# A change to a kernel

A Trainium2 kernel in Tile for eight cores. Each change is traced through the code before it is run; then its result is given, and at the end why.

## The inputs

From the reference program:

~~~python
D_MODEL = 2048
BATCH = 1
SEQ = 256
DEPTH = 1
GRID_W = 64
CTX_LEN = 256
EPS = 1e-6
POOL_GROUPS = 4
POOL_WINDOWS = (2, 4, 8, 16)
POOL_W = D_MODEL // 2
POOL_GC = POOL_W // POOL_GROUPS
POOL_OUT = D_MODEL // POOL_GROUPS
FOUR_GROUPS = 4
FOUR_W = D_MODEL // 2
FOUR_GC = FOUR_W // FOUR_GROUPS
D_SSD = D_MODEL
HEAD_DIM = 64
SSD_HEADS = D_SSD // HEAD_DIM
SSD_GROUPS = 4
HEADS_PER_GROUP = SSD_HEADS // SSD_GROUPS
D_STATE = 128
CONV_W = 5
CHUNK = 128
D_FF = ((8 * D_MODEL // 3 + 255) // 256) * 256
XBC = D_SSD + 2 * SSD_GROUPS * D_STATE
SSD_IN = XBC + 2 * SSD_HEADS
Z_OFF = SSD_IN
POOL_OFF = Z_OFF + D_SSD
FOUR_OFF = POOL_OFF + POOL_W
GATE_OFF = FOUR_OFF + FOUR_W
N_IN = GATE_OFF + 3 * D_MODEL
kernel_name = "hybrid_pool_fourier_ssd_prefix_dit"
_drawn_inputs = setup_float32
def setup_float32(seed: int = 0) -> dict:
    key = jax.random.key(0)
    ks = jax.random.split(key, 26)
    f32 = jnp.float32
    nrm = lambda k, shape, s: jax.random.normal(k, shape, f32) * s
    dt0 = jnp.exp(jax.random.uniform(ks[12], (DEPTH, 2, SSD_HEADS), f32, math.log(1e-3), math.log(1e-1)))
    return {
        "x": nrm(ks[0], (BATCH, SEQ, D_MODEL), 1.0),
        "c": nrm(ks[1], (BATCH, D_MODEL), 1.0),
        "ctx": nrm(ks[2], (BATCH, CTX_LEN, D_MODEL), 1.0),
        "c_ctx": nrm(ks[3], (D_MODEL,), 1.0),
        "w_ada": nrm(ks[4], (DEPTH, D_MODEL, 6 * D_MODEL), 0.5 * D_MODEL ** -0.5),
        "b_ada": nrm(ks[5], (DEPTH, 6 * D_MODEL), 0.01),
        "norm_mix_w": 1.0 + nrm(ks[6], (DEPTH, D_MODEL), 0.05),
        "norm_ffn_w": 1.0 + nrm(ks[7], (DEPTH, D_MODEL), 0.05),
        "w_in": nrm(ks[8], (DEPTH, D_MODEL, N_IN), D_MODEL ** -0.5),
        "conv_w": nrm(ks[9], (DEPTH, CONV_W, XBC), CONV_W ** -0.5),
        "conv_b": nrm(ks[10], (DEPTH, XBC), 0.01),
        "a_log": jnp.log(jax.random.uniform(ks[11], (DEPTH, 2, SSD_HEADS), f32, 1.0, 16.0)),
        "dt_bias": dt0 + jnp.log(-jnp.expm1(-dt0)),
        "d_skip": 1.0 + nrm(ks[13], (DEPTH, SSD_HEADS), 0.1),
        "ssd_norm_w": 1.0 + nrm(ks[14], (DEPTH, D_SSD), 0.05),
        "w_ssd_out": nrm(ks[15], (DEPTH, D_SSD, D_MODEL), D_SSD ** -0.5),
        "w_pool": nrm(ks[16], (DEPTH, POOL_GROUPS, POOL_GC, POOL_OUT), POOL_GC ** -0.5),
        "pool_scale": 1.0 + nrm(ks[17], (DEPTH, D_MODEL), 0.05),
        "w_fourier": nrm(ks[18], (DEPTH, FOUR_W, D_MODEL), FOUR_W ** -0.5),
        "w_out": nrm(ks[19], (DEPTH, D_MODEL, D_MODEL), D_MODEL ** -0.5),
        "w_ffn_gate": nrm(ks[20], (DEPTH, D_MODEL, D_FF), D_MODEL ** -0.5),
        "w_ffn_up": nrm(ks[21], (DEPTH, D_MODEL, D_FF), D_MODEL ** -0.5),
        "w_ffn_down": nrm(ks[22], (DEPTH, D_FF, D_MODEL), D_FF ** -0.5),
        "final_norm_w": 1.0 + nrm(ks[23], (D_MODEL,), 0.05),
    }
def setup_float32(seed=0):
    import zlib
    import numpy as np
    out = dict(_drawn_inputs(seed))
    spreads = {}
    factors = {'ctx': 5.477,
     'c_ctx': 5.234,
     'b_ada': 4.558,
     'norm_mix_w': 3.438,
     'norm_ffn_w': 3.723,
     'conv_b': 59.61,
     'd_skip': 200.0,
     'ssd_norm_w': 23.834,
     'pool_scale': 6.794}
    for name, (base, spread) in spreads.items():
        noise = np.random.default_rng([zlib.crc32(name.encode()), seed]).standard_normal(out[name].shape)
        drawn = base * np.exp(spread * noise) if base else spread * noise
        out[name] = __import__('jax').numpy.asarray(drawn.astype(out[name].dtype))
    for name, factor in factors.items():
        out[name] = (out[name] * factor).astype(out[name].dtype)
    return out
def setup_inputs():
    return {k: jnp.asarray(v).astype(jnp.bfloat16) for k, v in setup_float32(0).items()}
~~~

## The kernel

This version passes the check below. Parts that the changes do not touch are left out, as marked.

~~~python
import numpy as np
import ml_dtypes
from concourse import mybir
import concourse.bass as bass
BF = mybir.dt.bfloat16
F32 = mybir.dt.float32
ACT = mybir.ActivationFunctionType
ALU = mybir.AluOpType
ET = mybir.EngineType
RG = [list(range(8))]
EPS = 1e-6
CORE = ("core_a", "core_b", "hbm")
# ... lines 13 to 21 left out
def _box(n, w):
# ... lines 23 to 25 left out
    m = np.zeros((n, n))
    for r in range(n):
        m[r, lo[r]:hi[r]] = 1.0 / (hi[r] - lo[r])
    return m
def _constants():
    b16 = ml_dtypes.bfloat16
# ... lines 32 to 38 stand in the diff
    cc = np.zeros((8, 128, 2, 512), b16)
    for r in range(8):
        if r % 2 == 0:
            k1, k2, c1, c2 = C, S, C, -S
        else:
            w = (2, 4, 8, 16)[r // 2]
            k1 = (np.kron(_box(4, w), _box(64, w)) - np.eye(256)).T
            k2, c1, c2 = np.zeros((256, 256)), np.eye(256), np.zeros((256, 256))
        kc[r] = np.concatenate([k1, k2], axis=1).reshape(2, 128, 512).transpose(1, 0, 2)
        cc[r] = np.concatenate([c1, c2], axis=1).reshape(2, 128, 512).transpose(1, 0, 2)
    selc = np.zeros((128, 8), np.float32)
# ... lines 50 to 53 left out
def bc(ap, axis, shape):
    return ap.unsqueeze(axis).to_broadcast(shape)
def kernel(tc, ins, outs):
    nc = tc.nc
    PE, V, A, G = nc.tensor, nc.vector, nc.scalar, nc.gpsimd
    out = outs[0]
    tri_c, id_c, kc_c, cc_c, selc_c = [nc.inline_tensor(c, name=n) for c, n in zip(_constants(), ("k_tri", "k_id", "k_kc", "k_cc", "k_selc"))]
    pid = nc.sync.partition_id()
    pidA = nc.scalar.partition_id()
    grp = pid // 2
    grpP = nc.tensor.partition_id() // 2
    loads = []
    held = []
    def after(later, earlier, why):
        tc.add_manual_dep(later.ins, earlier.ins.name, mybir.DependencyInfo(mybir.DependencyClass.Sync, mybir.DependencyReason.DATA), reason=why)
# ... lines 69 to 76 left out
    with tc.tile_pool(name="big", bufs=1) as big, tc.tile_pool(name="sm", bufs=1) as sm, \
            tc.tile_pool(name="ps", bufs=8, space=bass.MemoryType.PSUM) as pp, \
            tc.manual_schedule(engines={ET.PE, ET.SP, ET.DVE, ET.Activation, ET.Pool}):
        def B(name, shape, off, dt=BF):
            return big.tile(shape, dt, name=name, offset=off)
        def T(name, shape, dt=BF, tag=None):
            return sm.tile(shape, dt, name=name, tag=tag or name)
        def PS(name, shape, dt=F32):
            return pp.tile(shape, dt, name=name, tag="bank")
        def mm(o, l, r, start=False, stop=False):
            return PE.matmul(o, l, r, start=start, stop=stop, skip_group_check=True)
        w1 = B("w1", [128, 16, 512], 0)
        wz = B("wz", [128, 16, 256], 16384)
# ... lines 90 to 95 left out
        xraw = B("xraw", [128, 2, 2048], 107520)
        craw = B("craw", [128, 2, 2048], 115712)
        xnT = B("xnT", [128, 16, 512], 123904)
        ada1 = B("ada1", [128, 16, 512], 140288)
        rows = T("rows", [48, 128])
        rowsA = T("rowsA", [16, 128])
        V.memset(rows[:], 0.0)
        cv = T("cv", [128, 2, 16])
        nc.scalar.dma_start(out=cv[:, 0, :], in_=ins["c"][0].rearrange("(p k) -> p k", p=128))
# ... lines 105 to 110 stand in the diff
        nc.scalar.dma_start(out=rowsA[12:14, :], in_=ins["norm_mix_w"][0][bass.ds(pidA * 256, 256)].rearrange("(j p) -> j p", p=128))
        nc.scalar.dma_start(out=rowsA[14:16, :], in_=ins["norm_ffn_w"][0][bass.ds(pidA * 256, 256)].rearrange("(j p) -> j p", p=128))
        small = []
        def ld(out, in_):
            small.append((out, in_))
        def rowld(r0, vec, off, n):
# ... lines 117 to 140 stand in the diff
            load(o, i)
            for _ in range(n):
                if small:
                    a, b = small.pop(0)
                    nc.sync.dma_start(out=a, in_=b)
        kp = lambda ap: ap.rearrange("(k p) n -> p k n", p=128)
        pk = lambda ap: ap.rearrange("(p k) n -> p k n", p=128)
        win = kp(ins["w_in"][0])
        wada = pk(ins["w_ada"][0])
        for tt in range(2):
# ... lines 151 to 160 stand in the diff
        V.memset(ones_m[:], 1.0)
        neghalf = T("neghalf", [128, 2], F32)
        G.memset(neghalf[:], -0.5)
        e8 = T("e8", [128, 8], F32)
        G.memset(e8[:], float(np.e))
        class Exchange:
# ... lines 167 to 171 left out
            def send(self, dst, src, pattern="R p f -> S p R f", how="repeat"):
                sem = self.cc.sems[self.n]
                self.n += 1
                self.open.append((sem, self.cc.remote_dma_broadcast_einops(dst, src, remote_sem=sem, **{how: pattern}), dst))
            def wait(self, n=1):
                for _ in range(n):
                    sem, inc, dst = self.open.pop(0)
                    self.cc.wait_inc(sem, inc, acquire=[dst])
            def close(self):
                self.cm.__exit__(None, None, None)
        def hilo(dst, src):
            V.tensor_copy(dst[:, 0:2], src)
            return V.tensor_tensor(dst[:, 2:4], src, dst[:, 0:2], ALU.subtract)
        adag = T("adag", [128, 8, 8], F32)
# ... lines 186 to 204 stand in the diff
                for kk in range(2):
                    for tt in range(2):
# ... lines 207 to 219 stand in the diff
        V.tensor_copy(colsA[:], colpA[:])
        bada_col = lambda ch: colsA[:, 0:12].rearrange("p (j c) -> p c j", c=6)[:, ch, :]
        rnorm(1, xraw, 1)
        adav = T("adav", [128, 2, 4], F32)
        sc_t = T("sc_t", [128, 2, 2], F32)
        for ch in (1, 0):
            ap1 = PS("ap1", [128, 2, 2])
            for j in range(2):
                for k in range(16):
                    mm(ap1[:, j, :], ada1[:, k, ch * 256 + j * 128:ch * 256 + (j + 1) * 128], cs[:, k, :], start=(j == 0 and k == 0), stop=(k == 15))
            for j in range(2):
                if ch == 1:
# ... lines 232 to 251 stand in the diff
        for h in range(2):
            load(wpf[:, 8 * h:8 * h + 8, :], win[:, 8 * h:8 * h + 8, bass.ds(grp * 256 - (pid % 2) * 1024 + 6208, 256)])
        hT = B("hT", [128, 16, 512], 140288)
        def modulate(c0, v, plan):
            for k in range(16):
                o, i, a, b = hT[:, k, c0:c0 + 256], xnT[:, k, c0:c0 + 256], adat(k, v), adat(k, v + 1)
# ... lines 258 to 261 left out
                    {"V": V, "G": G}[e].tensor_scalar(o, i, a, b, ALU.mult, ALU.add)
        modulate(0, 0, "VVG")
        uT = T("uT", [128, 4, 260])
        uTc = T("uTc", [128, 3, 260])
# ... lines 266 to 268 left out
        def proj(uo, c0, cts):
            n = len(cts)
            p_ = PS("pj", [128, 2, 256])
            for k in range(16):
                for i, ct in enumerate(cts):
                    mm(p_[:, i, :], w1[:, k, ct * 128:(ct + 1) * 128], hT[:, k, c0:c0 + 256], start=(i == 0 and k == 0), stop=(k == 15))
            A.copy(uo[:, cts[0]:cts[0] + n, 2:258], p_[:, 0:n, :])
        dtp = PS("dtp", [128, 4, 8])
        def dtproj(tts):
# ... lines 278 to 307 stand in the diff
        ada2 = []
        def load_wg(i):
            wgs.append(B("wg%d" % i, [128, 16, 256], 57344 + 8192 * i))
            for h in range(2):
                load(wgs[i][:, 8 * h:8 * h + 8, :], win[:, 8 * h:8 * h + 8, bass.ds(pid * 256 + 7232 + 2048 * i, 256)])
# ... lines 313 to 322 left out
        load(wpool[:], ins["w_pool"][0][bass.ds(grp, 1), :, bass.ds((pid % 2) * 256, 256)].rearrange("o (c p) e -> p (o c) e", p=128))
        load(wfour[:], kp(ins["w_fourier"][0]))
        for h in range(2):
            load(wssd[:, 8 * h:8 * h + 8, :], kp(ins["w_ssd_out"][0])[:, 8 * h:8 * h + 8, :])
        load_ada2(2)
        for h in range(2):
# ... lines 329 to 352 stand in the diff
        V.scalar_tensor_tensor(tmp8[:], dtv[:], -1.0, dtv[:], ALU.mult, ALU.min)
        A.activation(tmp8[:], tmp8[:], ACT.Exp)
        A.activation(tmp8[:], tmp8[:], ACT.Ln, bias=1.0)
        V.scalar_tensor_tensor(dtv[:], dtv[:], 0.0, tmp8[:], ALU.max, ALU.add)
        da2 = T("da2", [128, 2, 128], F32)
        G.memset(da2[:], 0.0)
        dac = T("dac", [128, 2, 8], F32)
        for tt in range(2):
# ... lines 361 to 368 left out
        for st in range(2):
            G.tensor_tensor(q4(xk, st), q4(xs, st), bc(brd[:, 16:20], 2, [128, 4, 64]), ALU.mult)
            for d in range(2):
# ... lines 372 to 377 stand in the diff
        mm(rp[64:128, :], da2[:, 1, 64:128], tri[:, 128:384], start=True)
        mm(rp[64:128, 0:128], da2[:, 0, 64:128], tri[:, 256:384], stop=True)
        R = T("R", [128, 256])
        V.tensor_copy(R[:], rp[:])
        V.tensor_tensor(R[32:64, :], rp[32:64, :], R[32:64, :], ALU.subtract)
        V.tensor_tensor(R[96:128, :], rp[96:128, :], R[96:128, :], ALU.subtract)
        cd = PS("cd", [128, 2, 8])
        onesf = tri[:, 128:256]
        mm(cd[:, 0, 0:4], tri[:, 256:384], dac[:, 0, 0:4], start=True)
        mm(cd[:, 0, 0:4], onesf, dac[:, 1, 0:4], stop=True)
        mm(cd[:, 1, 0:4], tri[:, 256:384], dac[:, 1, 0:4], stop=True)
        mm(cd[:, 0, 4:8], tri[:, 0:128], dac[:, 0, 4:8], stop=True)
        mm(cd[:, 1, 4:8], onesf, dac[:, 0, 4:8])
# ... lines 391 to 412 stand in the diff
        nA = T("nA", [128, 2, 8], F32)
        V.tensor_scalar(nA[:], asp[:], -1.0, None, ALU.mult)
        eA = B("eA", [128, 8, 256], 95232)
# ... lines 416 to 422 left out
        db1 = B("db1", [128, 4, 256], 115712, F32)
        CBf0 = T("CBf0", [128, 256])
        CBf1 = T("CBf1", [128, 128])
# ... lines 426 to 431 stand in the diff
                for i in range(2):
                    hd = 4 * d + 2 * hh + i
                    mm(bp[:, i, :], sel[:, hd, :], R[:], start=(i == 0), stop=True)
                for i in range(2):
# ... lines 436 to 440 left out
                    else:
                        V.tensor_scalar(db0[:, h, :], bp[:, i, 0:128], nA[:, 0, hd:hd + 1], 0.0, ALU.add, ALU.min)
                        V.tensor_scalar(db1[:, h, :], bp[:, i, :], nA[:, 1, hd:hd + 1], 0.0, ALU.add, ALU.min)
                A.activation(eA[:, 4 * d + 2 * hh:4 * d + 2 * hh + 2, :], bp[:], ACT.Exp)
                if d == 0 and hh == 0:
                    V.tensor_tensor(wdec[:], wdec[:], dtv[:, 2:4, :], ALU.mult)
                    for dd in range(2):
                        for st in range(2):
# ... lines 449 to 456 stand in the diff
        V.tensor_tensor(CBb1[:], cbp[:, 1, :], tri[:, 128:384], ALU.mult)
        for E_, CB, n in ((Ef0, CBf0, 256), (Ef1, CBf1, 128), (Eb0, CBb0, 128), (Eb1, CBb1, 256)):
            V.tensor_tensor(E_[:], E_[:], bc(CB[:], 1, [128, 4, n]), ALU.mult)
        V.tensor_tensor(eA[:], eA[:], bc(BC[:, 1, :], 1, [128, 8, 256]), ALU.mult)
        Y0 = B("Y0", [128, 8, 260], 107520)
        Y1 = B("Y1", [128, 8, 256], 107520 + 4160)
        Fg = B("Fg", [128, 8, 2, 256], 115840)
        Bg = T("Bg", [128, 8, 2])
# ... lines 465 to 474 stand in the diff
        uf = B("uf", [128, 2, 256], 129024)
        p_ = PS("pf", [128, 2, 256])
        for tt in range(2):
            for k in range(16):
                mm(p_[:, tt, :], hT[:, k, tt * 128:(tt + 1) * 128], wpf[:, k, :], start=(tt == 0 and k == 0), stop=(k == 15))
        A.copy(uf[:], p_[:])
# ... lines 481 to 487 left out
        def gates(i):
            p_ = PS("gt", [128, 2, 256])
# ... lines 490 to 495 left out
        first = True
        for pr in range(2):
            for st in range(2):
                mm(yp[:, pr, st * 128:(st + 1) * 128], xk[:, st, pr * 128:(pr + 1) * 128], ident[:], start=first)
                first = False
        for pr in range(2):
            for i in range(2):
# ... lines 503 to 505 left out
                mm(o, xd[0][:, 0, hc], Ef0[:, h, :])
                mm(o[:, 128:256], xd[0][:, 1, hc], Ef1[:, h, :])
                mm(o[:, 0:128], xd[1][:, 0, hc], Eb0[:, h, :])
# ... lines 509 to 528 stand in the diff
                mm(ssp[:, tt:tt + 1], sq[:, j, tt * 128:(tt + 1) * 128], ones_c[:], start=(tt == 0 and j == 0), stop=(j == 1))
        hilo(y0[:, 256:260], ssp[:])
        xb.send(Y0[:], y0[:])
        xb.send(Y1[:], y1[:])
        fp = PS("fp", [128, 2, 256])
        for o in range(2):
            for ct in range(2):
                for i in range(2):
                    mm(fp[:, o, :], cc_[:, ct, i * 256 + o * 128:i * 256 + (o + 1) * 128], gf[:, ct, i * 256:(i + 1) * 256], start=(o == 0 and ct == 0 and i == 0), stop=(ct == 1 and i == 1))
# ... lines 538 to 558 stand in the diff
        V.tensor_scalar(ssg[:], ssg[:], 0.25 / 512, EPS, ALU.mult, ALU.add)
        G.tensor_tensor(ssg[:].rearrange("p g t -> p (g t)"), ssg[:].rearrange("p g t -> p (g t)"), neghalf[:, 0:1].to_broadcast([128, 8]), ALU.pow)
        xb.wait(2)
        xb.close()
        dg8 = T("dg8", [128, 8, 128])
        V.tensor_tensor(dg8[:], bc(ident[:], 1, [128, 8, 128]), bc(ssg[:].rearrange("p g t -> p (g t)"), 2, [128, 8, 128]), ALU.mult)
        gates(2)
        rb = T("rb", [128, 4, 256], tag="cs4")
        for i in range(2):
            p_ = PS("rbp", [128, 2, 256])
            mm(p_[:].rearrange("p a b -> p (a b)"), ones_m[:], dg8[:, 4 * i:4 * i + 4, :].rearrange("p a b -> p (a b)"), start=True, stop=True)
            A.copy(rb[:, 2 * i:2 * i + 2, :], p_[:])
        ppl = PS("ypl", [128, 2, 256])
        for j in range(2):
            for ct in range(2):
                mm(ppl[:, j, :], wpool[:, ct, j * 128:(j + 1) * 128], Fg[:, bass.ds(grpP * 2 + 1, 1), ct, :].rearrange("p o t -> p (o t)"), start=(j == 0 and ct == 0), stop=(ct == 1))
        pfo = PS("yfo", [128, 2, 256])
        for j in range(2):
            for r in range(8):
# ... lines 578 to 584 stand in the diff
            V.tensor_tensor(yn[:, 2 * g:2 * g + 2, 1, :], Y1[:, 2 * g:2 * g + 2, :], bc(rb[:, g, :], 1, [128, 2, 256]), ALU.mult)
        V.scalar_tensor_tensor(ypl[:], th[:, 0], 1.0, ypl[:], ALU.add, ALU.mult)
        yfo = T("yfo_s", [128, 2, 256], F32)
        V.scalar_tensor_tensor(yfo[:], th[:, 1], 1.0, pfo[:], ALU.add, ALU.mult)
        V.tensor_tensor(ypl[:], ypl[:], yfo[:], ALU.add)
        gus = [B("gu%d" % q, [128, 4, 1408], 11264 * q) for q in range(4)]
# ... lines 591 to 601 left out
        D0 = B("D0", [128, 8, 256], 124032)
        D1 = B("D1", [128, 8, 260], 128128)
# ... lines 604 to 607 left out
        for j in range(2):
            for k in range(16):
                mm(ysp[j][:], wssd[:, k, j * 128:(j + 1) * 128], yn[:, k // 2, k % 2, :], start=(k == 0), stop=(k == 15))
            V.scalar_tensor_tensor(m32s[:, j, :], th[:, 2, j, :], 1.0, ysp[j][:], ALU.add, ALU.mult)
            held[:] = [V.tensor_tensor(mb[:, j, :], m32s[:, j, :], ypl[:, j, :], ALU.add)]
            xcd.send(C_[j][:], mb[:, j, :])
        xcd.wait(2)
        wdn = B("wdn", [128, 6, 2048], 45056)
# ... lines 616 to 621 stand in the diff
        for j in range(2):
            for tt in range(2):
                PE.transpose(xTp[:, j, tt * 128:(tt + 1) * 128], xown[:, tt, j * 128:(j + 1) * 128], ident[:])
        xT = T("xT", [128, 2, 256])
        A.copy(xT[:], xTp[:])
        bfp = PS("bfp", [128, 11])
        def bias_part(ms):
            for m in ms:
                for k in range(16):
                    mm(bfp[:, m:m + 1], gu(k, m), Bg[:, k // 2, k % 2:k % 2 + 1], start=(m == 0 and k == 0), stop=(k == 15))
# ... lines 632 to 636 left out
        xn32 = T("xn32", [128, 2, 256], F32, tag="dg")
        xhi = T("xhi", [128, 2, 256], tag="xc")
        xlo = T("xlo", [128, 2, 256], tag="xs")
        sq2 = T("sq2", [128, 2, 256], tag="sz")
        s0 = T("s0", [128, 256])
        s1 = T("s1", [128, 260])
        for j in range(2):
            V.scalar_tensor_tensor(xn32[:, j, :], olp[j][:], gm[:, j:j + 1], xT[:, j, :], ALU.mult, ALU.add)
            V.tensor_scalar((s0, s1)[j][:, 0:256], xn32[:, j, :], Af[:, j:j + 1], None, ALU.mult)
# ... lines 646 to 651 stand in the diff
                mm(ssp2[:, tt:tt + 1], sq2[:, j, tt * 128:(tt + 1) * 128], ones_c[:], start=(tt == 0 and j == 0), stop=(j == 1))
        held[:] = [hilo(s1[:, 256:260], ssp2[:])]
        xcd.send(D1[:], s1[:])
        xcd.wait(2)
        xcd.close()
        for q in range(3, 5):
# ... lines 658 to 680 stand in the diff
        G.tensor_tensor(sst[:], sst[:], neghalf[:], ALU.pow)
        dgr = T("dgr", [128, 2, 128])
        V.tensor_tensor(dgr[:], bc(ident[:], 1, [128, 2, 128]), bc(sst[:], 2, [128, 2, 128]), ALU.mult)
        rb2p = PS("rb2p", [128, 256])
# ... lines 685 to 692 stand in the diff
        for q in (5, 0, 1, 2, 3, 4):
            g_, u_, s_ = gsc[q % 2], usc[q % 2], sil[q % 2]
# ... lines 695 to 701 left out
            else:
                V.tensor_tensor(g_[:], acc[ga][:, gb, :], rb2[:], ALU.mult)
                A.activation(s_[0:64, :], g_[0:64, :], ACT.Silu, bias=bfs[0:64, 5:6])
                V.tensor_scalar(u_[64:128, :], g_[64:128, :], bfs[64:128, 5:6], None, ALU.add)
                V.tensor_copy(u_[0:64, :], u_[64:128, :])
                V.tensor_tensor(hid[0:64, 5, :], u_[0:64, :], s_[0:64, :], ALU.mult)
        def down(part, jj, s2, tt, qs, p_, first, nj):
            for i in range(2):
# ... lines 710 to 717 stand in the diff
        part1 = [B("part1%d" % j, [128, 8, 1, 128], 144576 + 2048 * j) for j in range(2)]
        E0 = B("E0", [128, 8, 2, 128], 132288)
        E1 = [B("E1%d" % j, [128, 8, 1, 128], 136384 + 2048 * j) for j in range(2)]
        pre = [PS("dn", [128, 2, 2, 128]) for _ in range(2)]
        for s2 in range(2):
            down(part0, 0, s2, 0, (5, 0, 1, 2, 3), pre[s2], True, 2)
        for s2 in range(4):
            if s2 < 2:
                p_ = pre[s2]
                down(part0, 0, s2, 0, (4,), p_, False, 2)
            else:
                p_ = PS("dn", [128, 2, 2, 128])
                down(part0, 0, s2, 0, (5, 0, 1, 2, 3, 4), p_, True, 2)
            evac(s2, part0, p_, s2)
# ... lines 732 to 764 stand in the diff
            rf = T("rf%d" % tt, [128, 1], F32)
            V.tensor_reduce(rf[:], F_[:, :, 256:258], axis=mybir.AxisListType.XY, op=ALU.add)
            V.tensor_scalar(rf[:], rf[:], 1.0 / 2048, EPS, ALU.mult, ALU.add)
            G.tensor_tensor(rf[:], rf[:], neghalf[:, 0:1], ALU.pow)
            o_ = B("o%d" % tt, [128, 8, 256], 115840 + 4096 * tt)
            for h in range(2):
                a = 4 * h
# ... lines 772 to 781 stand in the diff
~~~

## The check

Each version is built for the chip and then run in the instruction-level simulator with its race detector on. The run must end, and the outputs must be finite and agree with the reference within bounds. A version can fail by a data race, a semaphore race, a deadlock, NaN or inf, wrong values, a read of memory that it has not written, or a refusal by the build. The simulator fills memory that was never written with NaN and refuses most reads of bytes that still belong to an earlier tile. Tile gives a tile its slot at its first write; tiles of one tag take their slots in the order in which the code first writes them, while other ready work may be reordered; a deadlock over slots is found when the kernel is built.

## Change 1, to the kernel above

~~~diff
--- before.py
+++ after.py
@@ -32,7 +32,7 @@
     t = np.arange(128)
     U = (t[:, None] <= t[None, :]).astype(np.float32)
     L = (t[:, None] >= t[None, :]).astype(np.float32)
-    tri = np.concatenate([U, np.ones((128, 128), np.float32), L, np.eye(128, dtype=np.float32)], axis=1)
+    tri = np.concatenate([U, np.ones((128, 128), np.float32), L], axis=1).astype(b16)
     a = 2 * np.pi * np.outer(np.arange(256), np.arange(256)) / 256
     C, S = np.cos(a) / 16, np.sin(a) / 16
     kc = np.zeros((8, 128, 2, 512), b16)
@@ -105,6 +105,10 @@
         nc.scalar.dma_start(out=cv[:, 1, :], in_=ins["c_ctx"].rearrange("(p k) -> p k", p=128))
         ident = T("ident", [128, 128])
         nc.scalar.dma_start(out=ident[:], in_=id_c[:])
+        ones_c = T("ones_c", [128, 1])
+        V.memset(ones_c[:], 1.0)
+        warm = T("warm", [128, 1])
+        A.activation(warm[:], ones_c[:], ACT.Silu)
         bada = ins["b_ada"][0].rearrange("(c n) -> c n", c=6)
         for j in range(2):
             nc.scalar.dma_start(out=rowsA[6 * j:6 * j + 6, :], in_=bada[:, bass.ds(pidA * 256 + j * 128, 128)])
@@ -117,24 +121,26 @@
             ld(rows[r0:r0 + n, :], vec[bass.ds(off, n * 128)].rearrange("(j p) -> j p", p=128))
         brow = T("brow", [1, 288])
         V.memset(brow[0:1, 16:32], 0.0)
+        cbrow = T("cbrow", [1, 384])
         for ct in range(4):
             off = pid * 256 + ct * 128 if ct < 2 else 2048 + (ct - 2) * 512 + grp * 128
             ld(rows[16 + 5 * ct:21 + 5 * ct, :], ins["conv_w"][0][:, bass.ds(off, 128)])
             if ct >= 2:
                 rowld(36 + ct, ins["conv_b"][0], off, 1)
-        rowld(40, ins["ssd_norm_w"][0], pid * 256, 2)
-        rowld(42, ins["pool_scale"][0], pid * 256, 2)
+        ld(cbrow[0:1, 0:256], ins["conv_b"][0][bass.ds(pid * 256, 256)].unsqueeze(0))
+        ld(cbrow[0:1, 256:384], ins["conv_b"][0][bass.ds(2048 + grp * 128, 128)].unsqueeze(0))
         for i, n in enumerate(("dt_bias", "a_log")):
             ld(brow[0:1, 8 * i:8 * i + 8], ins[n][0][:, bass.ds(pid * 4, 4)].unsqueeze(0))
         ld(brow[0:1, 16:20], ins["d_skip"][0][bass.ds(pid * 4, 4)].unsqueeze(0))
         ld(brow[0:1, 32:288], ins["final_norm_w"][bass.ds(pid * 256, 256)].unsqueeze(0))
-        cbrow = T("cbrow", [1, 384])
-        ld(cbrow[0:1, 0:256], ins["conv_b"][0][bass.ds(pid * 256, 256)].unsqueeze(0))
-        ld(cbrow[0:1, 256:384], ins["conv_b"][0][bass.ds(2048 + grp * 128, 128)].unsqueeze(0))
+        rows2 = T("rows2", [4, 128])
+        ld(rows2[0:2, :], ins["ssd_norm_w"][0][bass.ds(pid * 256, 256)].rearrange("(j p) -> j p", p=128))
+        ld(rows2[2:4, :], ins["pool_scale"][0][bass.ds(pid * 256, 256)].rearrange("(j p) -> j p", p=128))
         selc = T("selc", [128, 8])
         ld(selc[:], selc_c[:])
-        tri = T("tri", [128, 512], F32)
-        ld(tri[:], tri_c[:])
+        trib = T("trib", [128, 384])
+        ld(trib[:], tri_c[:])
+        tri = T("tri", [128, 384], F32)
         kc = T("kc", [128, 2, 512], tag="cs4")
         cc_ = T("cc", [128, 2, 512], tag="cc")
         def load2(o, i, n=2):
@@ -151,10 +157,8 @@
             load(xraw[:, tt, :], ins["x"][0][tt * 128:(tt + 1) * 128, :])
         for ch in (1, 0):
             for h in range(2):
-                load2(ada1[:, 8 * h:8 * h + 8, ch * 256:(ch + 1) * 256], wada[:, 8 * h:8 * h + 8, bass.ds(ch * 2048 + pid * 256, 256)], 2 * (ch == 0))
+                load2(ada1[:, 8 * h:8 * h + 8, ch * 256:(ch + 1) * 256], wada[:, 8 * h:8 * h + 8, bass.ds(ch * 2048 + pid * 256, 256)], 2)
         load2(w1[:, 0:8, 0:256], win[:, 0:8, bass.ds(pid * 256, 256)])
-        ones_c = T("ones_c", [128, 1])
-        V.memset(ones_c[:], 1.0)
         ones_r = T("ones_r", [1, 128])
         V.memset(ones_r[:], 1.0)
         ones_m = T("ones_m", [128, 128])
@@ -186,19 +190,17 @@
         xa = Exchange(adag[:])
         cs = T("cs", [128, 16, 2])
         A.activation(cs[:].rearrange("p k v -> p v k"), cv[:], ACT.Silu)
-        ss = T("ss", [128, 4], F32)
+        ss = T("ss", [128, 4, 2], F32)
         junk = B("junk", [128, 2048], 57344)
         junk2 = B("junk2", [128, 2048], 61440)
         rst = T("rst", [128, 4], F32)
-        def sumsq(i, raw, tt, on_act):
-            if on_act:
-                A.activation(junk2[:], raw[:, tt, :], ACT.Square, accum_out=ss[:, i:i + 1])
-            else:
-                V.scalar_tensor_tensor(junk[:], raw[:, tt, :], 1.0, raw[:, tt, :], ALU.mult, ALU.mult, accum_out=ss[:, i:i + 1])
+        def sumsq(i, raw, tt):
+            V.scalar_tensor_tensor(junk[:, 0:960], raw[:, tt, 0:960], 1.0, raw[:, tt, 0:960], ALU.mult, ALU.mult, accum_out=ss[:, i, 0:1])
+            A.activation(junk2[:, 0:1088], raw[:, tt, 960:2048], ACT.Square, accum_out=ss[:, i, 1:2])
         def rnorm(i, raw, tt):
-            V.tensor_scalar(rst[:, i:i + 1], ss[:, i:i + 1], 1.0 / 2048, EPS, ALU.mult, ALU.add)
+            V.tensor_scalar(rst[:, i:i + 1], ss[:, i, 0:1], ss[:, i, 1:2], 2048 * EPS, ALU.add, ALU.add)
             G.tensor_tensor(rst[:, i:i + 1], rst[:, i:i + 1], neghalf[:, 0:1], ALU.pow)
-            V.tensor_scalar(raw[:, tt, :], raw[:, tt, :], rst[:, i:i + 1], None, ALU.mult)
+            V.tensor_scalar(raw[:, tt, :], raw[:, tt, :], rst[:, i:i + 1], float(np.sqrt(2048.0)), ALU.mult, ALU.mult)
         def xpose(raw, c0):
             for k2 in range(8):
                 tp = PS("tp", [128, 2, 256], BF)
@@ -207,13 +209,14 @@
                         k = 2 * k2 + kk
                         PE.transpose(tp[:, kk, tt * 128:(tt + 1) * 128], raw[:, tt, k * 128:(k + 1) * 128], ident[:])
                 dst = xnT[:, 2 * k2:2 * k2 + 2, c0:c0 + 256]
-                if k2 % 2 == 0:
-                    V.tensor_copy(dst, tp[:])
+                if k2 in (1, 4, 6):
+                    A.copy(dst, tp[:])
                 else:
-                    A.copy(dst, tp[:])
-        sumsq(0, xraw, 0, False)
-        sumsq(1, xraw, 1, True)
+                    last = V.tensor_copy(dst, tp[:])
+            return last
+        sumsq(0, xraw, 0)
         rnorm(0, xraw, 0)
+        sumsq(1, xraw, 1)
         colpA = PS("colpA", [128, 16], BF)
         PE.transpose(colpA[:], rowsA[:], ident[0:16, 0:16])
         colsA = T("colsA", [128, 16], F32)
@@ -232,20 +235,21 @@
                     V.tensor_scalar(sc_t[:, j, :], ap1[:, j, :], bada_col(1)[:, j:j + 1], 1.0, ALU.add, ALU.add)
                     V.tensor_scalar(adav[:, j, 0::2], sc_t[:, j, :], colsA[:, 12 + j:13 + j], None, ALU.mult)
                 else:
-                    held[:] = [V.tensor_scalar(adav[:, j, 1::2], ap1[:, j, :], bada_col(0)[:, j:j + 1], None, ALU.add)]
+                    V.tensor_scalar(adav[:, j, 1::2], ap1[:, j, :], bada_col(0)[:, j:j + 1], None, ALU.add)
             if ch == 1:
-                xpose(xraw, 0)
+                xdone = xpose(xraw, 0)
         xa.send(adag[:], adav[:].rearrange("p j v -> p (j v)"))
         xa.wait()
         xa.close()
         adat = lambda k, v: adag[:, k // 2, 4 * (k % 2) + v:4 * (k % 2) + v + 1]
         load2(w1[:, 8:16, 0:256], win[:, 8:16, bass.ds(pid * 256, 256)])
+        held[:] = [xdone]
         for tt in range(2):
             load2(craw[:, tt, :], ins["ctx"][0][tt * 128:(tt + 1) * 128, :])
+        load2(w1[:, :, 256:384], win[:, :, bass.ds(grp * 128 + 2048, 128)], 9)
         wdt = T("wdt", [128, 16, 8])
         for d in range(2):
             load2(wdt[:, :, 4 * d:4 * d + 4], win[:, :, bass.ds(pid * 4 + 3072 + 32 * d, 4)], 4)
-        load2(w1[:, :, 256:384], win[:, :, bass.ds(grp * 128 + 2048, 128)], 9)
         load2(w1[:, :, 384:512], win[:, :, bass.ds(grp * 128 + 2560, 128)])
         for h in range(2):
             load(wz[:, 8 * h:8 * h + 8, :], win[:, 8 * h:8 * h + 8, bass.ds(pid * 256 + 3136, 256)])
@@ -278,30 +282,35 @@
             for tt in tts:
                 for k in range(16):
                     mm(dtp[:, tt, :], hT[:, k, tt * 128:(tt + 1) * 128], wdt[:, k, :], start=(tt == 0 and k == 0), stop=(k == 15))
-        sumsq(2, craw, 0, True)
-        sumsq(3, craw, 1, True)
         proj(uT, 0, [0, 1])
-        dtproj((0, 1))
-        rnorm(2, craw, 0)
-        rnorm(3, craw, 1)
         colp = PS("colp", [128, 48], BF)
         PE.transpose(colp[:], rows[:], ident[0:48, 0:48])
         cols = T("cols", [128, 48], F32)
         V.tensor_copy(cols[:], colp[:])
-        bcp = PS("bcp", [128, 288])
-        mm(bcp[:], ones_r[:], brow[:], start=True, stop=True)
-        brd = T("brd", [128, 288], F32)
-        V.tensor_copy(brd[:, 0:20], bcp[:, 0:20])
-        A.copy(brd[:, 32:288], bcp[:, 32:288])
-        diag = T("diag", [128, 20, 128], tag="dg")
-        for i in range(10):
-            V.tensor_scalar(diag[:, i, :], ident[:], cols[:, 16 + i:17 + i], None, ALU.mult)
+        diag = T("diag", [128, 15, 128], tag="dg")
+        def mkdiag(a, b):
+            for i in range(a, b):
+                V.tensor_scalar(diag[:, i, :], ident[:], cols[:, 16 + i:17 + i], None, ALU.mult)
+        mkdiag(0, 10)
+        sumsq(2, craw, 0)
+        rnorm(2, craw, 0)
+        sumsq(3, craw, 1)
+        rnorm(3, craw, 1)
+        def conv_t(uo, dst):
+            p_ = PS("cvp", [128, 2, 256])
+            for tt in range(2):
+                mm(p_[:, tt, :], ones_r[:], cbrow[0:1, 0:256], start=(tt == 0))
+            for tt in range(2):
+                for ct in range(2):
+                    for tap in range(5):
+                        mm(p_[:, tt, ct * 128:(ct + 1) * 128], uo[:, ct, tap + tt * 128:tap + tt * 128 + 128], diag[:, 5 * ct + tap, :], stop=(ct == 1 and tap == 4))
+            A.activation(dst[:], p_[:], ACT.Silu)
+        xs = T("xs", [128, 2, 256], tag="xs")
+        xc = T("xc", [128, 2, 256], tag="xc")
+        conv_t(uT, xs)
+        proj(uT, 0, [2])
         xpose(craw, 256)
-        nega = T("nega", [128, 8], F32)
         modulate(256, 2, "VAVVG")
-        G.tensor_tensor(nega[:], e8[:], brd[:, 8:16], ALU.pow)
-        sel = B("sel", [128, 8, 128], 123904)
-        G.tensor_copy(sel[:], bc(selc[:], 2, [128, 8, 128]))
         load(kc[:], kc_c[bass.ds(pid, 1)].rearrange("o p a b -> p (o a) b"))
         load(cc_[:], cc_c[bass.ds(pid, 1)].rearrange("o p a b -> p (o a) b"))
         wgs = []
@@ -329,24 +338,33 @@
             load(wout[:, 8 * h:8 * h + 8, :], kp(ins["w_out"][0])[:, 8 * h:8 * h + 8, :])
         xown = T("xown", [128, 2, 256])
         load(xown[:], ins["x"][0].rearrange("(a p) d -> p a d", p=128)[:, :, bass.ds(pid * 256, 256)])
-        def conv_t(uo, dst):
-            p_ = PS("cvp", [128, 2, 256])
-            first = True
-            for tt in range(2):
-                mm(p_[:, tt, :], ones_r[:], cbrow[0:1, 0:256], start=first)
-                first = False
-                for ct in range(2):
-                    for tap in range(5):
-                        mm(p_[:, tt, ct * 128:(ct + 1) * 128], uo[:, ct, tap + tt * 128:tap + tt * 128 + 128], diag[:, 5 * ct + tap, :], stop=(ct == 1 and tap == 4))
-            A.activation(dst[:], p_[:], ACT.Silu)
-        xs = T("xs", [128, 2, 256], tag="xs")
-        xc = T("xc", [128, 2, 256], tag="xc")
-        conv_t(uT, xs)
-        proj(uT, 0, [2])
-        for i in range(10, 20):
-            V.tensor_scalar(diag[:, i, :], ident[:], cols[:, 16 + i:17 + i], None, ALU.mult)
+        bcp = PS("bcp", [128, 288])
+        mm(bcp[:], ones_r[:], brow[:], start=True, stop=True)
+        brd = T("brd", [128, 288], F32)
+        V.tensor_copy(brd[:, 0:20], bcp[:, 0:20])
+        A.copy(brd[:, 32:288], bcp[:, 32:288])
+        nega = T("nega", [128, 8], F32)
+        G.tensor_tensor(nega[:], e8[:], brd[:, 8:16], ALU.pow)
+        sel = B("sel", [128, 8, 128], 123904)
+        G.tensor_copy(sel[:], bc(selc[:], 2, [128, 8, 128]))
+        G.tensor_copy(tri[:], trib[:])
+        mkdiag(10, 15)
+        def conv_col(e, ct, acc):
+            w = lambda tap: cols[:, 16 + 5 * ct + tap:17 + 5 * ct + tap]
+            e.tensor_scalar(acc[:], uT[:, ct, 0:256], w(0), 0.0, ALU.mult, ALU.add)
+            for tap in range(1, 5):
+                src = uT[:, ct, tap:tap + 256]
+                if e is V:
+                    V.scalar_tensor_tensor(acc[:], src, w(tap), acc[:], ALU.mult, ALU.add)
+                else:
+                    G.tensor_scalar(gtmp[:], src, w(tap), 0.0, ALU.mult, ALU.add)
+                    G.tensor_tensor(acc[:], acc[:], gtmp[:], ALU.add)
+        gtmp = T("gtmp", [128, 256], F32)
+        accB = T("accB", [128, 256], F32)
+        accC = T("accC", [128, 256], F32)
+        conv_col(G, 2, accB)
         proj(uTc, 256, [0, 1])
-        dtproj((2, 3))
+        dtproj((0, 1, 2, 3))
         dtv = T("dtv", [128, 4, 8], F32)
         tmp8 = T("tmp8", [128, 4, 8], F32)
         V.tensor_tensor(dtv[:], dtp[:], bc(brd[:, 0:8], 1, [128, 4, 8]), ALU.add)
@@ -372,6 +390,19 @@
                 G.tensor_tensor(q4(xd[d], st), q4(xs, st), bc(dtv[:, st, 4 * d:4 * d + 4], 2, [128, 4, 64]), ALU.mult)
         proj(uTc, 256, [2])
         proj(uT, 0, [3])
+        conv_col(V, 3, accC)
+        conv_t(uTc, xc)
+        Bc = T("Bc", [128, 2, 128])
+        p_ = PS("bct", [128, 2, 128])
+        for tt in range(2):
+            mm(p_[:, tt, :], ones_r[:], cbrow[0:1, 256:384], start=(tt == 0))
+        for tt in range(2):
+            for tap in range(5):
+                mm(p_[:, tt, :], uTc[:, 2, tap + tt * 128:tap + tt * 128 + 128], diag[:, 10 + tap, :], stop=(tap == 4))
+        A.activation(Bc[:], p_[:], ACT.Silu)
+        BC = T("BC", [128, 2, 256])
+        for i, acc in enumerate((accB, accC)):
+            A.activation(BC[:, i, :], acc[:], ACT.Silu, bias=cols[:, 38 + i:39 + i])
         rp = PS("rp", [128, 256])
         mm(rp[0:64, :], da2[:, 0, 0:64], tri[:, 0:256], start=True)
         mm(rp[0:64, 128:256], da2[:, 1, 0:64], tri[:, 0:128], stop=True)
@@ -391,22 +422,12 @@
         mm(cd[:, 1, 4:8], tri[:, 0:128], dac[:, 1, 4:8], stop=True)
         wdec = T("wdec", [128, 2, 8], F32)
         V.tensor_tensor(wdec[:], cd[:], dac[:], ALU.subtract)
-        conv_t(uTc, xc)
-        BC = T("BC", [128, 2, 256])
-        p_ = PS("bcc", [128, 2, 256])
-        for i in range(2):
-            for tap in range(5):
-                mm(p_[:, i, :], diag[:, 10 + 5 * i + tap, :], uT[:, 2 + i, tap:tap + 256], start=(i == 0 and tap == 0), stop=(tap == 4))
-        for i in range(2):
-            A.activation(BC[:, i, :], p_[:, i, :], ACT.Silu, bias=cols[:, 38 + i:39 + i])
-        Bc = T("Bc", [128, 2, 128])
-        p_ = PS("bct", [128, 2, 128])
-        for tt in range(2):
-            mm(p_[:, tt, :], ones_r[:], cbrow[0:1, 256:384], start=(tt == 0))
-            for tap in range(5):
-                mm(p_[:, tt, :], uTc[:, 2, tap + tt * 128:tap + tt * 128 + 128], diag[:, 10 + tap, :], stop=(tap == 4))
-        A.activation(Bc[:], p_[:], ACT.Silu)
         A.activation(wdec[:], wdec[:], ACT.Exp)
+        zp = PS("zp", [128, 2, 256])
+        def zproj(j):
+            for k in range(16):
+                mm(zp[:, j, :], wz[:, k, j * 128:(j + 1) * 128], hT[:, k, 0:256], start=(j == 0 and k == 0), stop=(k == 15))
+        zproj(0)
         asp = PS("asp", [128, 2, 8])
         for st in range(2):
             mm(asp[:, st, :], R[:, st * 128:(st + 1) * 128], selc[:], start=(st == 0), stop=True)
@@ -426,6 +447,8 @@
         CBb0 = T("CBb0", [128, 128])
         CBb1 = T("CBb1", [128, 256])
         cbp = PS("cbp", [128, 2, 256])
+        for st in range(2):
+            mm(cbp[:, st, :], BC[:, 0, st * 128:(st + 1) * 128], BC[:, 1, :], start=(st == 0), stop=True)
         for d in range(2):
             for hh in range(2):
                 bp = PS("bp", [128, 2, 256])
@@ -449,8 +472,6 @@
                             G.tensor_tensor(q4(xw[dd], st), q4(xc, st), bc(wdec[:, st, 4 * dd:4 * dd + 4], 2, [128, 4, 64]), ALU.mult)
             for E_, D_ in (((Ef0, df0), (Ef1, df1)), ((Eb0, db0), (Eb1, db1)))[d]:
                 A.activation(E_[:], D_[:], ACT.Exp)
-        for st in range(2):
-            mm(cbp[:, st, :], BC[:, 0, st * 128:(st + 1) * 128], BC[:, 1, :], start=(st == 0), stop=True)
         V.tensor_tensor(CBf0[:], cbp[:, 0, :], tri[:, 0:256], ALU.mult)
         V.tensor_tensor(CBf1[:], cbp[:, 1, 128:256], tri[:, 0:128], ALU.mult)
         V.tensor_tensor(CBb0[:], cbp[:, 0, 0:128], tri[:, 256:384], ALU.mult)
@@ -465,10 +486,7 @@
         fl = lambda t_: t_[:].rearrange("p r c t -> p r (c t)")
         xb = Exchange(Y0[:], Y1[:], fl(Fg), Bg[:])
         tz = T("tz", [128, 2, 256])
-        zp = PS("zp", [128, 2, 256])
-        for j in range(2):
-            for k in range(16):
-                mm(zp[:, j, :], wz[:, k, j * 128:(j + 1) * 128], hT[:, k, 0:256], start=(j == 0 and k == 0), stop=(k == 15))
+        zproj(1)
         A.activation(tz[:], zp[:], ACT.Tanh, scale=0.5)
         sz = T("sz", [128, 2, 256], tag="sz")
         V.scalar_tensor_tensor(sz[:], tz[:], 1.0, zp[:], ALU.add, ALU.mult)
@@ -509,20 +527,37 @@
                 mm(o, xd[1][:, 1, hc], Eb1[:, h, :])
                 mm(o, hst[:, 0, hc], eA[:, h, :])
                 mm(o, hst[:, 1, hc], eA[:, 4 + h, :], stop=True)
+        colp2 = PS("colp2", [128, 4], BF)
+        PE.transpose(colp2[:], rows2[:], ident[0:4, 0:4])
+        cols2 = T("cols2", [128, 4], F32)
+        V.tensor_copy(cols2[:], colp2[:])
         yz = T("yz", [128, 2, 256])
         V.tensor_tensor(yz[:], yp[:], sz[:], ALU.mult)
         sq = T("sq", [128, 2, 256])
         V.tensor_tensor(sq[:], yz[:], yz[:], ALU.mult)
         y0 = T("y0", [128, 260])
         y1 = T("y1", [128, 256])
-        V.tensor_scalar(y0[:, 0:256], yz[:, 0, :], cols[:, 40:41], 0.5, ALU.mult, ALU.mult)
-        V.tensor_scalar(y1[:], yz[:, 1, :], cols[:, 41:42], 0.5, ALU.mult, ALU.mult)
+        V.tensor_scalar(y0[:, 0:256], yz[:, 0, :], cols2[:, 0:1], 0.5, ALU.mult, ALU.mult)
+        V.tensor_scalar(y1[:], yz[:, 1, :], cols2[:, 1:2], 0.5, ALU.mult, ALU.mult)
         gf = B("gf", [128, 2, 512], 132096)
         for ct in range(2):
             p_ = PS("gp", [128, 512])
             for tt in range(2):
                 mm(p_[:], uf[:, tt, ct * 128:(ct + 1) * 128], kc[:, tt, :], start=(tt == 0), stop=(tt == 1))
             A.copy(gf[:, ct, :], p_[:])
+        av = T("av", [128, 4, 2], F32)
+        def ada_part(i):
+            p2 = PS("ap2", [128, 2])
+            for j in range(2):
+                for k in range(16):
+                    mm(p2[:, j:j + 1], ada2[i][:, k, j * 128:(j + 1) * 128], cs[:, k, 0:1], start=(j == 0 and k == 0), stop=(k == 15))
+            V.tensor_tensor(av[:, i, :], p2[:], bada_col((3, 4, 2, 5)[i]), ALU.add)
+        ada_part(0)
+        bfo = T("bfo", [128, 2])
+        V.tensor_copy(bfo[:], av[:, 0, :])
+        ada_part(1)
+        Af = T("Af", [128, 2], F32)
+        V.scalar_tensor_tensor(Af[:], av[:, 1, :], 1.0, colsA[:, 14:16], ALU.add, ALU.mult)
         ssp = PS("ssp", [128, 2])
         for tt in range(2):
             for j in range(2):
@@ -538,21 +573,8 @@
         f0 = T("f0", [128, 2, 256])
         A.copy(f0[:], fp[:])
         xb.send(fl(Fg), f0[:].rearrange("p c t -> p (c t)"))
-        av = T("av", [128, 4, 2], F32)
-        def ada_part(i):
-            p2 = PS("ap2", [128, 2])
-            for j in range(2):
-                for k in range(16):
-                    mm(p2[:, j:j + 1], ada2[i][:, k, j * 128:(j + 1) * 128], cs[:, k, 0:1], start=(j == 0 and k == 0), stop=(k == 15))
-            V.tensor_tensor(av[:, i, :], p2[:], bada_col((3, 4, 2, 5)[i]), ALU.add)
-        ada_part(0)
-        bfo = T("bfo", [128, 2])
-        V.tensor_copy(bfo[:], av[:, 0, :])
         xb.send(Bg[:], bfo[:])
         xb.wait(2)
-        ada_part(1)
-        Af = T("Af", [128, 2], F32)
-        V.scalar_tensor_tensor(Af[:], av[:, 1, :], 1.0, colsA[:, 14:16], ALU.add, ALU.mult)
         gates(1)
         ssg = T("ssg", [128, 4, 2], F32)
         V.tensor_reduce(ssg[:], Y0[:, :, 256:260].rearrange("p (g c) (h t) -> p g t c h", c=2, h=2), axis=mybir.AxisListType.XY, op=ALU.add)
@@ -578,7 +600,7 @@
                 mm(pfo[:, j, :], wfour[:, r, j * 128:(j + 1) * 128], Fg[:, 2 * (r // 2), r % 2, :], start=(j == 0 and r == 0), stop=(r == 7))
         ypl = T("ypl_s", [128, 2, 256], F32)
         for j in range(2):
-            A.activation(ypl[:, j, :], ppl[:, j, :], ACT.Copy, scale=cols[:, 42 + j:43 + j])
+            A.activation(ypl[:, j, :], ppl[:, j, :], ACT.Copy, scale=cols2[:, 2 + j:3 + j])
         yn = B("yn", [128, 8, 2, 256], 132288)
         for g in range(4):
             V.tensor_tensor(yn[:, 2 * g:2 * g + 2, 0, :], Y0[:, 2 * g:2 * g + 2, 0:256], bc(rb[:, g, :], 1, [128, 2, 256]), ALU.mult)
@@ -616,6 +638,7 @@
         ada_part(2)
         gm = T("gm", [128, 2], F32)
         V.tensor_scalar(gm[:], av[:, 2, :], 0.5, None, ALU.mult)
+        G.memset(wdn[64:128, 5, :], 0.0)
         for q in range(3):
             load(wdn[:, q, :], ins["w_ffn_down"][0][q * 128:(q + 1) * 128, :])
         xTp = PS("xTp", [128, 2, 256], BF)
@@ -646,6 +669,12 @@
             A.activation(sq2[:, j, :], xn32[:, j, :], ACT.Square)
             if j == 0:
                 xcd.send(D0[:], s0[:])
+        V.tensor_copy(xhi[:], xn32[:])
+        G.tensor_tensor(xlo[:], xn32[:], xhi[:], ALU.subtract)
+        gu5 = B("gu5", [128, 16, 128], 95232)
+        for q in range(4):
+            V.tensor_copy(gu5[:, 4 * q:4 * q + 4, :].rearrange("p k (a c) -> p k a c", a=2), gus[q][:].rearrange("p k (a c) -> p k a c", a=2)[:, :, :, 640:704])
+        bias_part((6, 7, 8, 9, 10, 5))
         ssp2 = PS("ssp2", [128, 2])
         for tt in range(2):
             for j in range(2):
@@ -658,23 +687,18 @@
             load(wdn[:, q, :], ins["w_ffn_down"][0][q * 128:(q + 1) * 128, :])
         load(wdn[0:64, 5, :], ins["w_ffn_down"][0][640:704, :])
         load_ada2(3)
-        V.tensor_copy(xhi[:], xn32[:])
-        G.tensor_tensor(xlo[:], xn32[:], xhi[:], ALU.subtract)
-        gu5 = B("gu5", [128, 16, 128], 95232)
-        for q in range(4):
-            V.tensor_copy(gu5[:, 4 * q:4 * q + 4, :].rearrange("p k (a c) -> p k a c", a=2), gus[q][:].rearrange("p k (a c) -> p k a c", a=2)[:, :, :, 640:704])
-        bias_part((6, 7, 8, 9, 10, 5))
         bfs = T("bfs", [128, 11], F32)
         V.tensor_copy(bfs[:], bfp[:])
         acc = [PS("acc%d" % i, [128, 2, 256]) for i in range(6)]
         order = [5, 0, 6, 1, 7, 2, 8, 3, 9, 4, 10]
         slot = {m: (i // 2, i % 2) for i, m in enumerate(order)}
-        def ffn_half(j, D):
-            for i, m in enumerate(order):
+        def ffn(j, D, rs):
+            for m in order:
                 a_, b_ = slot[m]
-                for r in range(8):
+                for r in rs:
                     mm(acc[a_][:, b_, :], gu(2 * r + j, m), D[:, r, 0:256], start=(j == 0 and b_ == 0 and r == 0), stop=(j == 1 and r == 7))
-        ffn_half(0, D0)
+        for q in range(4):
+            ffn(0, D0, (2 * q, 2 * q + 1))
         sst = T("sst", [128, 2], F32)
         V.tensor_reduce(sst[:], D1[:, :, 256:260].rearrange("p r (h t) -> p t r h", h=2), axis=mybir.AxisListType.XY, op=ALU.add)
         V.tensor_scalar(sst[:], sst[:], 1.0 / 2048, EPS, ALU.mult, ALU.add)
@@ -685,8 +709,9 @@
         mm(rb2p[:], ones_m[:], dgr[:].rearrange("p a b -> p (a b)"), start=True, stop=True)
         rb2 = T("rb2", [128, 256])
         A.copy(rb2[:], rb2p[:])
-        ffn_half(1, D1)
+        ffn(1, D1, range(8))
         hid = B("hid", [128, 6, 256], 148672)
+        V.memset(hid[64:128, 5, :], 0.0)
         gsc = [B("gsc%d" % i, [128, 256], 151744 + 1024 * i, F32) for i in range(2)]
         usc = [B("usc%d" % i, [128, 256], 153792 + 1024 * i, F32) for i in range(2)]
         sil = [B("sil%d" % i, [128, 256], 155840 + 1024 * i, F32) for i in range(2)]
@@ -710,8 +735,7 @@
                 for j in range(nj):
                     et = 2 * (2 * s2 + i) + (j if nj == 2 else jj)
                     for q in qs:
-                        kk = 128 if q < 5 else 64
-                        mm(p_[:, i, j, :], wdn[0:kk, q, et * 128:(et + 1) * 128], hid[0:kk, q, tt * 128:(tt + 1) * 128], start=(first and i == 0 and j == 0 and q == qs[0]), stop=(q == 4))
+                        mm(p_[:, i, j, :], wdn[:, q, et * 128:(et + 1) * 128], hid[:, q, tt * 128:(tt + 1) * 128], start=(first and i == 0 and j == 0 and q == qs[0]), stop=(q == 4))
         def evac(n, part, p_, s2):
             (V.tensor_copy if n % 2 == 0 else A.copy)(part[:, 2 * s2:2 * s2 + 2], p_[:])
         part0 = B("part0", [128, 8, 2, 128], 140480)
@@ -732,33 +756,29 @@
         F_s = [B("F%d" % tt, [128, 8, 258], 107520 + 4160 * tt) for tt in range(2)]
         xe = Exchange(fl(E0), fl(E1[0]), fl(E1[1]), F_s[0][:], F_s[1][:])
         xe.send(fl(E0), fl(part0), "R p S t -> S p R t", "rearrange")
-        for jj in range(2):
-            for s2 in range(4):
-                p_ = PS("dn", [128, 2, 1, 128])
-                down(part1[jj], jj, s2, 1, (5, 0, 1, 2, 3, 4), p_, True, 1)
-                evac(s2, part1[jj], p_, s2)
-            xe.send(fl(E1[jj]), fl(part1[jj]), "R p S t -> S p R t", "rearrange")
-            if jj == 0:
-                ada_part(3)
-                dgf = T("dgf", [128, 2, 128])
-                for j in range(2):
-                    V.tensor_scalar(dgf[:, j, :], ident[:], av[:, 3, j:j + 1], None, ALU.mult)
-        def reduce_rows(tt):
+        def residual(tt):
             ts_ = slice(tt * 128, (tt + 1) * 128)
             xf = PS("xf", [128, 2, 128])
             for j in range(2):
                 mm(xf[:, j, :], xhi[:, j, ts_], ident[:], start=(j == 0))
                 mm(xf[:, j, :], xlo[:, j, ts_], ident[:])
-            for j in range(2):
-                for r in range(8):
-                    mm(xf[:, j, :], E0[:, r, j, :] if tt == 0 else E1[j][:, r, 0, :], dgf[:, j, :], stop=(r == 7))
+            return xf
+        def add_partials(tt, xf, j):
+            for r in range(8):
+                mm(xf[:, j, :], E0[:, r, j, :] if tt == 0 else E1[j][:, r, 0, :], dgf[:, j, :], stop=(r == 7))
+        def send_rows(tt, xf):
             fo = T("fo%d" % tt, [128, 258])
             ss4 = T("ss4_%d" % tt, [128, 1], F32)
-            A.activation(sq2[:, 0, :], xf[:].rearrange("p a b -> p (a b)"), ACT.Square, accum_out=ss4[:])
-            V.tensor_tensor(fo[:, 0:256], xf[:].rearrange("p a b -> p (a b)"), brd[:, 32:288], ALU.mult)
+            flat = xf[:].rearrange("p a b -> p (a b)")
+            A.activation(sq2[:, 0, :], flat, ACT.Square, accum_out=ss4[:])
+            V.tensor_tensor(fo[:, 0:256], flat, brd[:, 32:288], ALU.mult)
             V.tensor_copy(fo[:, 256:257], ss4[:])
             V.tensor_tensor(fo[:, 257:258], ss4[:], fo[:, 256:257], ALU.subtract)
             xe.send(F_s[tt][:], fo[:])
+        def reduce_rows(tt, xf):
+            for j in range(2):
+                add_partials(tt, xf, j)
+            send_rows(tt, xf)
         def finish(tt):
             ts_ = slice(tt * 128, (tt + 1) * 128)
             F_ = F_s[tt]
@@ -772,10 +792,27 @@
                 V.tensor_scalar(o_[:, a:a + 3, :], F_[:, a:a + 3, 0:256], rf[:], None, ALU.mult)
                 A.activation(o_[:, a + 3:a + 4, :], F_[:, a + 3:a + 4, 0:256], ACT.Copy, scale=rf[:])
                 nc.sync.dma_start(out=out[0, ts_, a * 256:(a + 4) * 256], in_=o_[:, a:a + 4, :].rearrange("p a c -> p (a c)"))
-        xe.wait(3)
-        reduce_rows(0)
-        reduce_rows(1)
+        for jj in range(2):
+            for s2 in range(4):
+                p_ = PS("dn", [128, 2, 1, 128])
+                down(part1[jj], jj, s2, 1, (5, 0, 1, 2, 3, 4), p_, True, 1)
+                evac(s2, part1[jj], p_, s2)
+            xe.send(fl(E1[jj]), fl(part1[jj]), "R p S t -> S p R t", "rearrange")
+            if jj == 0:
+                ada_part(3)
+                dgf = T("dgf", [128, 2, 128])
+                for j in range(2):
+                    V.tensor_scalar(dgf[:, j, :], ident[:], av[:, 3, j:j + 1], None, ALU.mult)
+                xf0 = residual(0)
+                xe.wait(1)
+                reduce_rows(0, xf0)
+                xf1 = residual(1)
+        xe.wait(1)
+        add_partials(1, xf1, 0)
         xe.wait(2)
+        add_partials(1, xf1, 1)
+        send_rows(1, xf1)
+        finish(0)
+        xe.wait(1)
+        finish(1)
         xe.close()
-        finish(0)
-        finish(1)
~~~

### Trace

1. Hunks in order.
 - `tri`: eye block dropped, bf16, staged in `trib`, cast into `tri`.
 - `ones_c` moved up; `warm` new.
 - `cbrow` loads reordered; `rows2` [4,128] takes ssd_norm and pool_scale.
 - `load2` counts; `ss` [128,4,2]; split `sumsq`; rescaled `rnorm`; `xpose` returns `last`; `held` changes.
 - `diag` 20 to 15; `mkdiag`, `conv_t`, `bcp`, `nega`, `sel` moved; `conv_col` with `gtmp`, `accB`, `accC`.
 - `dtproj` merged; `Bc`, `BC`, `zproj`, `cbp` moved; `cols2`; `ada_part(0/1)` earlier.
 - Zeroed `wdn` and `hid` tails, K=128 in `down`; `gu5` and `bias_part` earlier; `ffn` split by r.
 - `xe` tail reordered.

2. Constants. `tri` holds U at 0:128, ones at 128:256, L at 256:384. Printed uses stop at 384: `tri[:, 128:384]`, `tri[:, 256:384]`, `tri[:, 0:256]`. `ld(trib[:], tri_c[:])` moves bf16 to bf16 with no cast, and `G.tensor_copy(tri[:], trib[:])` writes fp32 SBUF before `rp` and `cd`. Zeros and ones are exact in bf16. Lines 361-368 are left out, so a use of column 384 there cannot be excluded; none is printed.

3. Are all deferred loads issued before their readers? Entries printed in `small`: 4 conv_w, 2 conv_b rows, 2 `cbrow`, 2 of dt_bias/a_log, 1 d_skip, 1 final norm, 2 `rows2`, selc, trib: 16. Pops: ada1 4x2=8, w1 2 (10), w1 2 (12), craw 4 (16), w1[256:384] up to 9 more, wdt 8. All are queued before `PE.transpose(colp[:], rows[:]...)`, the first printed reader. Rows 40 to 43 of `rows` keep the value of `V.memset(rows[:], 0.0)`, and the 40..43 readers shown now use `cols2`. `rows2` rows 0:2 and 2:4 are both written, so `ident[0:4, 0:4]` transposes four written rows. The output has 4 bf16 elements per partition, an even count, as the Trainium skill's PSUM page wants for a transpose's paired writes.

4. Norms. DVE covers 0:960 and ACT 960:2048, 1088 columns, so the two accumulators sum all 2048. `rst` = (a+b+2048·EPS)^-0.5, and the last multiply by sqrt(2048) gives (mean+EPS)^-0.5. Both columns `ss[:, i, 0:1]` and `1:2` are written before `rnorm(i)` for i = 0, 1, 2, 3. The pointer scalar is fp32 and the second scalar an immediate, which is legal.

5. `held[:] = [xdone]`: the loop runs ch=1 first, so `xdone` exists before it is used. In `xpose`, k2=7 is not in (1, 4, 6), so `last` is the DVE copy for k2=7. It depends on nothing from craw. No cycle shows.

6. Convolutions. `conv_t` uses diag 0..9, ready by `mkdiag(0, 10)`; `Bc` uses 10..14, ready by `mkdiag(10, 15)`. The bias matmul for tt=0 clears the bank; tt=1 finds columns 256:512 clear and overwrites; the taps then add. No second start follows, so no partial sum is lost.
 `conv_col(G, 2, accB)` reads `uT[:, 2]`, written by `proj(uT, 0, [2])`; tap weights are cols 26..30. `conv_col(V, 3, accC)` follows `proj(uT, 0, [3])`, with cols 31..35. The biases are cols 38 and 39. `gtmp` is bound before the first call. Every Pool operand is SBUF. The halo writes at columns 0, 1, 258, 259 are in left-out lines; the old matmul read the same `tap:tap + 256` windows, and neither those writes nor the buffer changed.

7. Moved scalars. `brd` is written before `nega`, `dtv` and `xk` read it. `sel` at 123904 lies in `xnT` (123904 to 140288); it now follows `modulate(256, ...)`, the last reader of `xnT`. `dtproj((0, 1, 2, 3))` starts only at tt=0, k=0, after both halves of hT.

8. PSUM. `zp` is first written in `zproj(0)` and held until `sz`. `zproj(1)` carries no start, and the columns j=1 have clear bits, so they overwrite on k=0. Meanwhile `asp`, `cbp` and a `bp` are live: with `zp` that is 4 of 8 banks, more with two `bp` in flight, still short of 8. In the FFN phase `acc` takes six banks and `rb2p` a seventh; `bfp` and `ssp2` have readers ahead of `rb2p`. No later write is needed to free a bank.

9. `ffn(0, D0, (2q, 2q+1))`: for q=0, m=5 starts bank 0 at r=0; m=0 shares bank 0 with b_=1 and no start. For q=1..3 r is 2..7, never 0, so every pass adds. m=10, slot (5, 0), starts its own bank. `ffn(1, D1, range(8))` has j=1 and no start. Each half-bank receives 16 products.

10. `down` at K=128. `wdn` row 5 spans 65536 to 69632; partitions 64:128 come from `G.memset(wdn[64:128, 5, :], 0.0)` and 0:64 from the load. `hid[64:128, 5, :]` is zeroed by DVE before `down`. Could the memset hit older data still needed? It precedes the q=0..2 loads, and `wdn` takes its bytes at that first write, at the same point in the program as before; `gates(1)` and `gates(2)` precede it. Products are 0·0, not NaN.

11. Earlier `gu5` (95232 to 99328): it needs only `gus` and the release of `eA`'s range, whose readers are far earlier. `bias_part` reads `Bg`, awaited under `xb`, and `gu5`, written just before. `ada_part(1)` moves across no printed `load_ada2`; the body of that helper is left out. `xb` send order stays Y0, Y1, Fg, Bg with two `wait(2)`.

12. `xe`, where the FIFO decides. Sends: E0, then E1[0]; `xe.wait(1)` pops E0; `reduce_rows(0)` appends F0; jj=1 appends E1[1]. The list is E1[0], F0, E1[1]. `xe.wait(1)` pops E1[0], matching `add_partials(1, xf1, 0)`. `xe.wait(2)` pops F0 and E1[1], matching j=1 and `finish(0)`. F1 is then sent and the last `wait(1)` pops it before `finish(1)`. Across cores, does F0 depend on anything later? It needs only E0 from every peer, which each sends before waiting. No cycle. Each send has its own semaphore, `sems[self.n]`. `dgf` is written before `reduce_rows(0)`. `xf1` holds one bank through four `dn` tiles, and its bits survive since starts there clear only their own banks.

13. Space. Named growth is about 2.4 KiB: `trib` 768, three fp32 tiles 3072, `rows2` 256, less 512 for `tri` and 1280 for `diag`. The total cannot be formed, as tiles are left out.

14. Nothing printed fails. The riskiest new access is the read of `E1[1]` and `F_s[0]` after the reordered waits, closed by `xe.wait(2)` popping exactly F0 and E1[1]. The remaining doubt is space and unseen users of `tri` or `cols`. The forecast is a pass.

Verdict before the run: it passes the check (chance of passing: 83 in 100).

### Result

The version passed the check.

## Why change 1 passed

A near version read memory that it had not written, or went out of bounds:

~~~text
concourse.bass_interp.WorkerFailure: Worker process crashed during simulation: 2 (exit code 1), 3 (exit code 1), 6 (exit code 1)
Worker 2 raised RuntimeError: Attempt to read data for sbuf tensor E11_1862 (id: 154) accessed memory that's potentially conflicting with
- yn_1260 (line 81, id: 115)
(The other workers' errors are in this exception's `raised`, and on stderr.)
~~~

From that version to this one:

~~~diff
--- before.py
+++ after.py
@@ -810,8 +810,7 @@
         xe.wait(1)
         add_partials(1, xf1, 0)
-        xe.wait(1)
+        xe.wait(2)
         add_partials(1, xf1, 1)
         send_rows(1, xf1)
-        xe.wait(1)
         finish(0)
         xe.wait(1)
~~~

The riskiest place is the rewritten tail of `xe`, where `wait` pops receipts in send order through `self.open.pop(0)`. `xe.wait(1)` inside the `jj == 0` arm takes E0. F0 is then sent by `reduce_rows(0, xf0)`, and only afterwards is E1[1] sent in the `jj = 1` trip. The list is therefore E1[0], F0, E1[1].

After the loop `xe.wait(1)` takes E1[0], which `add_partials(1, xf1, 0)` reads. `xe.wait(2)` takes F0 and E1[1] before `add_partials(1, xf1, 1)` reads E1[1].

A declared wait gates later accesses to the tiles named in `acquire=[dst]`; here, a wait that names F0 does not hold the read of E1[1]. In the near version the second `xe.wait(1)` took F0, so the read of E1[1] had no gate. Its receipt was taken only after `send_rows(1, xf1)`.

The message names that pair: `E11` against `yn`. `yn` covers 132288 to 140480 and E1[1] covers 138432 to 140480, so the unarrived bytes still belonged to `yn`. Worker 2 stopped on it; workers 3 and 6 crashed as well, but their errors are not printed.

The deciding rule comes from the code's FIFO and the settled meaning of the wait; the ownership refusal comes from the message. Chip behaviour was not run.

The trace in hindsight. The forecast was right. Step 12 decided it: it ran the FIFO with F0 between E1[0] and E1[1] and matched each pop to its read; step 14 named that same access as the riskiest.

Step 13 is false in "about 2.4 KiB": its own five terms, 768 + 3072 + 256 - 512 - 1280, give 2304 bytes, 2.25 KiB. Step 9 is false in "Each half-bank receives 16 products": `order` has 11 entries, so the second half of `acc[5]` receives none.

Steps 2 and 6 rested on left-out lines (361-368, the halo writes), as did step 11 for `load_ada2`. The result settles, for the simulator, the doubts about space and about unseen users of `tri` and `cols`.

To carry over. When a change interleaves new sends among the waits of one exchange whose receipts are popped in send order, list the queue at each wait and check that the tile read next has been popped, since matching totals do not show it.
